# A change to a kernel

A Trainium2 kernel in raw Bass. Each change is traced through the code before it is run; then its result is given, and at the end why.

## The inputs

From the reference program:

~~~python
D_MODEL = 1024
BATCH = 1
SEQ = 256
DEPTH = 1
DEC_BATCH = 1
DEC_SEQ = 64
PAST_LEN = 256
CHUNK = 64
QBLOCK = 128
RMS_EPS = 1e-6
SSM_GROUPS = 32
SSM_GROUP_CH = 16
SSM_WIDTH = SSM_GROUPS * SSM_GROUP_CH
SSM_STATE = 64
DT_MIN = 0.001
DT_MAX = 0.1
MLA_HEADS = 8
QK_NOPE = 64
QK_ROPE = 32
QK_HEAD = QK_NOPE + QK_ROPE
V_HEAD = 64
Q_LORA = 384
KV_LORA = 256
ROPE_BASE = 10000.0
MLA_WIDTH = MLA_HEADS * V_HEAD
MEM_TOKENS = 256
MEM_HEADS = 4
MEM_HEAD = 128
MEM_WIDTH = MEM_HEADS * MEM_HEAD
N_BRANCHES = 3
IN_WIDTH = SSM_WIDTH + Q_LORA + KV_LORA + QK_ROPE + MEM_WIDTH + N_BRANCHES * D_MODEL
N_EXPERT_GROUPS = 4
EXPERTS_PER_GROUP = 8
N_EXPERTS = N_EXPERT_GROUPS * EXPERTS_PER_GROUP
TOP_K_IN_GROUP = 2
EXPERT_FF = 256
kernel_name = "hybrid_s5_mla_memxattn_hiermoe_stream_step"
~~~

The reference program's inputs, by name, type and shape:

~~~text
x_prompt: float32 [1, 256, 1024]
x_sample: float32 [1, 64, 1024]
cache_mla_ckv: float32 [1, 1, 256, 256]
cache_mla_kpe: float32 [1, 1, 256, 32]
cache_ssm_re: float32 [1, 1, 32, 64]
cache_ssm_im: float32 [1, 1, 32, 64]
cache_mem_k: float32 [1, 1, 256, 4, 128]
cache_mem_v: float32 [1, 1, 256, 4, 128]
mem_prompt: float32 [1, 256, 1024]
g_attn: float32 [1, 1024]
w_in: float32 [1, 1024, 4768]
ssm_a_re: float32 [1, 32, 64]
ssm_a_im: float32 [1, 32, 64]
ssm_log_dt: float32 [1, 32]
ssm_b_re: float32 [1, 32, 64, 16]
ssm_b_im: float32 [1, 32, 64, 16]
ssm_c_re: float32 [1, 32, 16, 64]
ssm_c_im: float32 [1, 32, 16, 64]
ssm_d: float32 [1, 512]
w_glu: float32 [1, 512, 2048]
g_qlat: float32 [1, 384]
w_uq: float32 [1, 384, 768]
g_kvlat: float32 [1, 256]
w_ukv: float32 [1, 256, 1024]
g_qn: float32 [1, 96]
g_kn: float32 [1, 96]
w_o_mla: float32 [1, 512, 1024]
g_mem: float32 [1, 1024]
w_mem_kv: float32 [1, 1024, 1024]
g_mqn: float32 [1, 128]
g_mkn: float32 [1, 128]
w_o_mem: float32 [1, 512, 1024]
w_out: float32 [1, 1024, 1024]
g_ffn: float32 [1, 1024]
w_rg: float32 [1, 1024, 4]
b_rg: float32 [1, 4]
w_re: float32 [1, 1024, 32]
b_re: float32 [1, 4, 8]
w_e1: float32 [1, 32, 1024, 256]
w_e3: float32 [1, 32, 1024, 256]
w_e2: float32 [1, 32, 256, 1024]
~~~

## The kernel

This version passes the check below. Parts that the changes do not touch are left out, as marked.

~~~python
import math
from contextlib import ExitStack
import numpy as np
import concourse.bass as bass
from concourse import mybir
F32 = mybir.dt.float32
I32 = mybir.dt.int32
ALU = mybir.AluOpType
ACT = mybir.ActivationFunctionType
AX = mybir.AxisListType
D = 1024
KD = D // 128
SEQ, DEC, PAST, MEMT = 256, 64, 256, 256
TOK = SEQ + DEC
TILES = [(0, 128), (128, 128), (256, 64)]
NT = len(TILES)
# ... lines 17 to 27 left out
NE, FF = NG * EPG, 256
B = 32
PAIRS, TEAM = NE // 2, 128 // B
TEAMS = NE // TEAM
# ... lines 32 to 79 left out
CHUNKS = [("u0", KD, 256), ("u1", KD, 256), ("qm0", KD, 256), ("qm1", KD, 256), ("mk0", KD, 256),
# ... lines 81 to 96 left out
CHUNK_NO = {c[0]: n for n, c in enumerate(CHUNKS)}
# ... lines 98 to 102 left out
KQ_UNITS = [("k", j, half) for j in range(5) for half in (0, 1)] + [("q", t, half) for t in range(NT) for half in (0, 1)]
NORM_LAG, KQ_LAG, KQ_BUFS = 1, 4, 5
RING = 5
STATES = 5
def across(unit):
    _, t, _, nh = unit
# ... lines 109 to 159 left out
        for _ in range(n):
# ... lines 161 to 239 left out
LAST_WOUT = [("wout", 2, 0), ("wout", 2, 1), ("wout", 0, 2)]
SUMS = [(2, (0, 1)), (0, (0,)), (0, (1,)), (1, (0,)), (1, (1,))]
# ... lines 242 to 261 left out
UNIT_NO = {k: n for n, (k, _) in enumerate(UNITS)}
# ... lines 263 to 280 left out
NORM_HEADS = {"x": 1, "m": 1, "ql": 1, "ck": 1, "qm": MH, "mk": MH, "kq": 4, "f": 1}
def norm_rows(key):
# ... lines 283 to 285 left out
    if kind == "kq":
        what, j, _ = KQ_UNITS[n]
# ... lines 288 to 292 left out
    def mark(self, ins, sem=None, by=1):
# ... lines 294 to 300 left out
def build(nc, a, o, scratch):
    ctx = ExitStack()
    with ctx:
# ... lines 304 to 315 left out
        (qT,), _ = place(at0, ("qT", [128, H, TOK]))
        (X,), _ = place(at0, ("X", [128, NT, D]))
        (cst, halves), at2 = place(at1, ("cst", [128, NCONST]), ("halves", [128, 4]))
        (sums, rstd, means), at3 = place(at2, ("sums", [128, len(NORMS), 4]), ("rstd", [128, len(NORMS), 4]), ("means", [128, len(NORMS), 4]))
        (hid, hidT, WG, tmp, rid_ov), _ = place(at2, ("hid", [128, 2, 128]), ("hidT", [128, 2, 128]), ("WG", [128, TOK]), ("tmp", [128, NT, 128]),
                                          ("rid_ov", [128, 2, NT]))
        (ovcmp,), ov_end = place(at2 + size(hid.shape) + size(hidT.shape) + size(WG.shape), ("ovcmp", [1, NOV, NE]))
# ... lines 323 to 325 left out
        (bbar, btmp), _ = place(at4, ("bbar", [128, 2, GP, CH]), ("btmp", [128, 4, GP, CH]))
        (KQ, ropet), _ = place(at4, ("KQ", [128, KQ_BUFS, 4, QK]), ("ropet", [128, 2, 2, 4, ROPE]))
        (gateB, turnt), turnt_end = place(at4, ("gateB", [128, KD, TOK]), ("turnt", [128, 2, 2, SEQ // 2]))
        (tab1, gx), gx_end = place(at3, ("tab1", [128, 2, TOK]), ("gx", [128, KD]))
        assert turnt_end <= at5 and gx_end <= at4
        (h2,), _ = place(at4, ("h2", [128, NT, D]))
        (qlat, ckv), at6 = place(at5, ("qlat", [128, NT, QL]), ("ckv", [128, 5, KVL + ROPE]))
        (gateA,), _ = place(at5, ("gateA", [128, KD, TOK]))
        (Ek, ncmp, jcmp, cnt, tp), _ = place(
            at5, ("Ek", [128, 3, NT, NE]), ("ncmp", [128, NE, NJ]), ("jcmp", [128, 2, NT, NJ]), ("cnt", [128, 4, NE]),
            ("tp", [128, 2, NT, NE]))
        (yT,), _ = place(at5 + size([128, 2, D // 2]), ("yT", [128, KD, 128]))
        (yb, xg, S, Sg, xT), at_routes = place(at5, ("yb", [128, 2, D // 2]), ("xg", [128, D]), ("S", [128, NT, 128]), ("Sg", [128, NT, 128]),
# ... lines 339 to 349 left out
        (rs, ridg, ovf, ovi), routes_end = place(at_routes, ("rs", [128, 24, NT]), ("ridg", [128, 2, NT, TEAMS]), ("ovf", [1, 2, OV_TEAMS * TEAM]),
# ... lines 351 to 355 left out
        (mkT, qmT), _ = place(at8 + 22528, ("mkT", [128, 2, MH, MEMT]), ("qmT", [128, MH, TOK]))
        (ckT, qlT, V, kT), _ = place(at8, ("ckT", [128, 2, 576]), ("qlT", [128, 3, TOK]), ("V", [128, 5, 512]), ("kT", [128, H, 576]))
        (braw, bpad, craw, cpad), at10 = place(at9, ("braw", [128, 2, GP, CH]), ("bpad", [128, 2, GP, 2, CH]), ("craw", [128, 2, 4, ST]),
                                            ("cpad", [128, 2, 4, 2, ST]))
        (P, PT), _ = place(at9, ("P", [128, 3, 512]), ("PT", [128, 2, 512]))
        (early,), at11 = place(at10, ("early", [128, NEARLY]))
        (trig, wB, wC, rotA, rotB, hS, tab0), at12 = place(
            at11, ("trig", [128, 2, GP, BASE]), ("wB", [128, 2, 4, 128]), ("wC", [128, 2, 4, 128]),
            ("rotA", [128, 2, TOK]), ("rotB", [128, 2, TOK]), ("hS", [128, STATES, 2, TOK]), ("tab0", [128, 2, TOK]))
        tabs = (tab0, tab1)
        (finrow,), _ = place(at11, ("finrow", [GP, 4, 128]))
        (hT, oTmem, oTmla), at13 = place(at12, ("hT", [128, KD, TOK]), ("oTmem", [128, 4, TOK]), ("oTmla", [128, 4, TOK]))
        (gsmall,), _ = place(at12 + size(hT.shape) + size(oTmem.shape), ("gsmall", [128, QL + KVL + 2 * QK + 2 * MD]))
        late = max(at13, at8 + 4 * 16384 + 5 * 8192)
        (uT, gelu, mtmp, mergedT, *W), at14 = place(late, ("uT", [128, 4, TOK]), ("gelu", [128, 2, TOK]), ("mtmp", [128, 2, TOK]),
                                                    ("mergedT", [128, KD, TOK]), *[(f"W{i}", [128, WSLOT]) for i in range(WSLOTS)])
        gsig = gelu
        (crossed0,), crossed_end = place(at4 + size(bbar.shape) + size(btmp.shape), ("crossed0", [128, 2, TOK]))
        (crossed1,), _ = place(late + size(uT.shape) + size(gelu.shape), ("crossed1", [128, 2, TOK]))
# ... lines 375 to 377 left out
        (s5raw, dtraw), _ = place(late + 10240, ("s5raw", [GP, 5, 128]), ("dtraw", [GP, 2]))
        E13, E2 = [None] * UPS, [None] * DOWNS
        at = at8
        for kind, n in (("up", 0), ("up", 1), ("down", 0), ("down", 1), ("up", 2), ("up", 3), ("down", 2), ("down", 3), ("down", 4)):
            if kind == "up":
                (E13[n],), at = place(at, (f"E13_{n}", [128, 2, KD, FF]))
            else:
# ... lines 385 to 390 stand in the diff
        AB, ROWS, Y = LAST_RANKS, 5, 6
        HT = slice(256, 384)
        SUM = dict(zip(SUMS, [UNIT_NO[key] % RING for key in (LAST_WOUT[NT - 1], ("yT", 2, 0), ("yT", 2, 1), ("route", 2))] + [YB]))
        assert len({AB, ROWS, Y, *SUM.values()}) == 8
        def const(name, rows_=128):
            x, y = CONST[name] if name in CONST else EARLY[name]
            return (cst if name in CONST else early)[0:rows_, x:y]
# ... lines 398 to 402 left out
        g_qn, g_kn = gsmall[:, o1:o1 + QK], gsmall[:, o1 + QK:o1 + 2 * QK]
        g_mq, g_mk = gsmall[:, o1 + 2 * QK:o1 + 2 * QK + MD], gsmall[:, o1 + 2 * QK + MD:]
        names = """x0_loaded x1_loaded x2_loaded x_again gx_loaded params_loaded ident_loaded const_loaded early_loaded warm_ready gains_loaded mem_loaded s5_loaded cache_loaded
            gffn_loaded router_loaded psum_full emptied_act emptied_dve sums_ready rstd_ready h_ready mem_ready
            s5_raw_ready s5_scaled s5_mag_ready s5_reduced s5_sin_ready s5_den s5_rden s5_padded s5_angles s5_trig turn_tables
            bu_full bu_free h_state y_full y_skipped y_square y_inner y_tanh z_ready finals_copied finals_full
            finals_out ql_ready ck_ready qm_ready mk_ready scores_max sums_inverted shares_ready kq_ready gcol_ready gcol_loaded merged h2_ready
# ... lines 410 to 416 stand in the diff
        down_loaded = [sem(f"down_loaded{i}") for i in range(DOWNS)]
        def bank(key):
            return PS[:, UNIT_NO[key] % RING, :]
        def emptied_at(n):
            who = UNITS[n][1]
            return s["emptied_" + who], sum(1 for _, w in UNITS[:n + 1] if w == who)
        def chunk(name, kt, cols):
            return W[SLOT_OF[CHUNK_NO[name]]][:, 0:kt * cols].rearrange("p (k n) -> p k n", k=kt)
        def chunk_view(name):
            _, kt, cols = CHUNKS[CHUNK_NO[name]]
# ... lines 427 to 465 left out
        def _(sp):
            st = Steps(sp, None)
            stored = []
            def store(dst, src):
                stored.append(st.mark(sp.dma_start(dst, src), s["stored"], 16))
# ... lines 471 to 511 left out
            for n in range(2):
                r = slice(128 * n, 128 * n + 128)
# ... lines 514 to 541 left out
            def load_up(e):
                for k0, k1 in ((0, KD),) if e < NE - 1 else ((0, LAST_K), (LAST_K, KD)):
                    for n in range(2):
                        sp.dma_start(E13[e % UPS][:, n, k0:k1, :], e13_src[n][:, e, k0:k1, :])                            .then_inc(up_loaded[e % UPS] if k0 == 0 else s["last_up_loaded"], 16)
            def load_down(e):
                for j0, j1 in ((0, 2),) if e < NE - 1 else ((0, 1), (1, 2)):
                    sp.dma_start(E2[e % DOWNS][:, j0:j1, :], e2_src[:, e, j0:j1, :])                        .then_inc(down_loaded[e % DOWNS] if j0 == 0 else s["last_down_loaded"], 16)
# ... lines 549 to 582 left out
            for n, (sem_, value) in enumerate(((s["first_gates"], 1), (s["ab_full"], 1))):
# ... lines 584 to 605 left out
            with sp.If(teams > 0):
                sp.wait_ge(s["y_mm"], PAIRS)
                with sp.Fori(0, OV_TEAMS) as i:
                    sp.wait_ge(s["ov_done"], i + 1)
# ... lines 610 to 615 left out
                sp.wait_ge(s["ov_done"], OV_TEAMS + 1)
            for n, (t, cs) in enumerate(SUMS):
                f, rows_ = TILES[t]
# ... lines 619 to 625 left out
        def _(pe):
            mm = nc.tensor.matmul
# ... lines 628 to 726 left out
            def s5_turn(q):
# ... lines 728 to 734 left out
                mm(PS[:, BU + 1, 0:TOK], wB[x:x + 32, 1, t, :], crossed(t)[x:x + 32], start=True, stop=True).then_inc(s["bu_full"], 1)
# ... lines 736 to 753 left out
            def attention(kind, units, step, m):
# ... lines 755 to 759 left out
                    _, t, h0, heads = units[m]
# ... lines 761 to 836 left out
            def branch(kind, d):
                groups = groups_of(kind)
                g = max(g for g, (d0, _) in enumerate(groups) if d0 <= d)
# ... lines 840 to 854 left out
            for kind, *which in MIDDLE:
                if kind in ("mem", "mla"):
                    attention(kind, MEM_UNITS if kind == "mem" else MLA_UNITS, *which)
                elif kind in run:
                    run[kind](*which)
                elif kind.startswith(("gate", "out")):
                    branch(kind, *which)
                elif kind in CHUNK_NO:
                    projection(kind, *which)
                elif kind == "last_y":
# ... lines 865 to 879 left out
            def route(t):
# ... lines 881 to 885 left out
                for k in range(KD):
                    ins = mm(out[0:n, 0:NG + NE], yT[:, k, 0:n], wr[:, k, :], start=(k == 0), stop=(k == KD - 1))
                end(ins)
            both = Ek[:, 2]
            def first_ranks():
                pe.wait_ge(s["onehot_ready"], 1)
                pe.wait_ge(s["const_loaded"], 16)
                mm(PS[:, YB, 0:NE], const("upper"), both[:, 0, :], start=True, stop=True).then_inc(s["rank_full"], 1)
            def next_ranks():
                pe.wait_ge(s["onehot_ready"], 2)
                mm(PS[:, YB, NE:2 * NE], const("upper"), both[:, 1, :], start=True, stop=False)
                mm(PS[:, YB, NE:2 * NE], const("ones"), both[:, 0, :], start=False, stop=True).then_inc(s["rank_full"], 1)
                for t in range(NT - 1):
                    mm(PS[:, LAST_RANKS, 0:2 * NE], const("ones"), both[:, t:t + 1, :].broadcast_to([128, 2, NE]), start=(t == 0), stop=False)
            def last_ranks():
                pe.wait_ge(s["onehot_ready"], NT)
                mm(PS[:, LAST_RANKS, 0:NE], const("upper", DEC), both[0:DEC, 2, :], start=False, stop=False)
                mm(PS[:, LAST_RANKS, NE:2 * NE], const("ones", DEC), both[0:DEC, 2, :], start=False, stop=True).then_inc(s["rank_full"], 1)
            def warming(out, cols):
                mm(PS[:, out, 0:cols], ident, h2[:, 0, 0:cols], start=True, stop=True)
            def seed(n):
                t, cs = SUMS[n]
                rows_ = TILES[t][1]
                for c in cs:
                    r = 64 * c if len(cs) > 1 else 0
                    ins = mm(PS[r:r + rows_, SUM[SUMS[n]], :], ident[0:rows_, 0:rows_], X[0:rows_, t, 512 * c:512 * c + 512],
                             start=True, stop=False)
                return ins
# ... lines 914 to 936 stand in the diff
                    f, n = TILES[t]
                    token_major((kind, g, t), use(f"wout{g}"), 0, 128 * DGROUPS[g][1], mergedT, f, n, KD,
                                s["merged"] if (kind, g, t) == TAIL[0] else None)
                elif kind == "yT":
                    if which[0] == NT - 1:
                        choose_first(0, 0)
                    rows_turned(*which)
# ... lines 944 to 962 left out
            pe.wait_ge(s["emptied_dve"], sum(1 for _, w in UNITS if w == "dve"))
            pe.wait_ge(s["emptied_act"], sum(1 for _, w in UNITS if w == "act"))
            def row_transposes(h, bank_, full):
                for k in range(4):
                    ins = nc.tensor.transpose(PS[:, bank_, 128 * k:128 * k + 128], xg[:, 4 * h + k::KD], ident)
                ins.then_inc(full, 1)
            def x_transposes(g, h):
                if h == 0:
                    pe.wait_ge(s["rows_ready"], 2 * g + 2)
                elif g > 0:
                    pe.wait_ge(s["xt_ready"], 2 * g + 1)
                row_transposes(h, ROWS if g > 0 else ROWS + h, s["xt_full"])
            def weight_transposes(full):
                for t, (f, n) in enumerate(TILES):
                    ins = nc.tensor.transpose(PS[:, ROWS, f:f + n], Sg[0:n, t, :], ident[0:n, 0:n])
                ins.then_inc(full, 1)
# ... lines 979 to 981 left out
            def up(p):
# ... lines 983 to 985 left out
                for k in range(KD):
                    if k == 4:
                        pe.wait_ge(s["xt_ready"], 2 * (p // 2) + 2)
                    if (p, k) == (PAIRS - 1, LAST_K):
                        pe.wait_ge(s["last_up_loaded"], 32)
                    ins = up_products(k, [(2 * p + n) % UPS for n in range(2)], 64 * (p % 2))
                ins.then_inc(s["ab_full"], 1)
            def first_up():
                for e in range(2):
                    pe.wait_ge(up_loaded[e], 32)
                for m, (full, x_half) in enumerate(((s["first_gates"], True), (s["ab_full"], False))):
                    for k in range(KD):
                        if x_half and k % 4 == 0:
                            pe.wait_ge(s["xt_ready"], k // 4 + 1)
                        ins = up_products(k, range(2), 0, slice(m, m + 1))
                    ins.then_inc(full, 1)
            def up_products(k, slots, place_, which=slice(0, 2)):
                for n, slot in enumerate(slots):
                    for j in range(2):
                        r = 64 * n + B * j
                        ins = mm(PS[r:r + B, AB, 128 * which.start:128 * which.stop], xT[:, k, place_ + B * n:place_ + B * n + B],
# ... lines 1007 to 1014 left out
            def down(p):
# ... lines 1016 to 1018 left out
                if p > 0:
                    pe.wait_ge(s["y_dve"], p)
                    pe.wait_ge(s["y_act"], p)
                second = (s["last_down_loaded"], 16) if p == PAIRS - 1 else None
                down_products([(2 * p + n) % DOWNS for n in range(2)], p % 2, second).then_inc(s["y_mm"], 1)
            def down_products(slots, par, second=None):
                for j in range(2):
                    if j == 1 and second is not None:
                        pe.wait_ge(*second)
                    for c in range(2):
                        for n, slot in enumerate(slots):
                            r = 64 * c + B * n
                            ins = mm(PS[r:r + B, Y, :], hidT[:, par, 64 * n + B * j:64 * n + B * j + B],
                                     E2[slot][:, j, 512 * c:512 * c + 512], start=(j == 0), stop=(j == 1))
                return ins
            def sum_products(n, first, last):
                t, cs = SUMS[n]
                f, rows_ = TILES[t]
                for c in cs:
                    r = 64 * c if len(cs) > 1 else 0
                    ins = mm(PS[r:r + rows_, SUM[SUMS[n]], :], WG[:, f:f + rows_], yb[:, c, :], start=first, stop=last)
                return ins
            def add_team(g, ns):
                for n in ns:
                    if n == 0:
# ... lines 1044 to 1059 stand in the diff
                    up(p)
# ... lines 1061 to 1067 stand in the diff
                elif p % 2 == 1 and p < PAIRS - 1:
                    x_transposes(p // 2 + 1, 0)
                if p % 2 == 0:
                    spread(p // 2)
# ... lines 1072 to 1083 stand in the diff
                    pe.wait_ge(s["ov_gated"], i + 1)
                    pe.wait_ge(s["ov_xt_ready"], 2 * i + 2)
                    weight_transposes(s["ov_weights_full"])
                    pe.wait_ge(s["ov_w"], 16 * 3 * TEAM * i + 16 * 3 * TEAM)
                    for h in range(2):
                        for k in range(KD):
                            ins = up_products(k, [2 * h, 2 * h + 1], 64 * h)
# ... lines 1091 to 1099 left out
                    for n in range(len(SUMS)):
                        sum_products(n, True, True).then_inc(s["ov_sum_full"], 1)
        @block.scalar
        def _(act):
            st = Steps(act, s["act_step"])
            fn = nc.scalar.activation
            junk_at = [None] * 4
            def full(key):
                act.wait_ge(s["psum_full"], UNIT_NO[key] + 1)
                return bank(key)
            def empty(dst, src, func=ACT.Copy, **kw):
                return st.mark(fn(dst, src, func, **kw), s["emptied_act"])
            def empty_rows(dst, src, n):
                parts = column_parts(n, dst.free_size())
                return [st.mark(fn(dst[:, part], src[r:r + n, 0:part.stop - part.start], ACT.Copy),
                                s["emptied_act"] if part.stop == dst.free_size() else None) for r, part in parts]
            def sumsq(key, srcs, *after):
                n = norm_rows(key)
                st.after(*after)
                for h, src in enumerate(srcs):
# ... lines 1120 to 1124 left out
                    ins = fn(junk[0:n, 256 * q:256 * q + w], src, ACT.Square, accum_out=sums[0:n, NORM_NO[key], h:h + 1])
# ... lines 1126 to 1132 left out
            for t, (f, n) in enumerate(TILES):
                src = full(("xT", t, 1))
                for k in range(4):
                    ins = fn(hT[:, 4 + k, f:f + n], src[:, k * n:k * n + n], ACT.Copy, scale=gx[:, 4 + k:5 + k])
                    st.mark(ins, s["emptied_act"] if k == 3 else None)
            act.wait_ge(s["s5_loaded"], 16 * 5)
            fn(s5raw[:, 4, :].rearrange("q (g p) -> q g p", g=2), dtraw[:, :, None].broadcast_to([GP, 2, ST]),
               ACT.Exp).then_inc(s["s5_raw_ready"], 1)
            def s5_functions():
                act.wait_ge(s["s5_scaled"], 1)
                fn(s5tmp[:, 2, :], s5tmp[:, 0, :], ACT.Exp).then_inc(s["s5_mag_ready"], 1)
                act.wait_ge(s["s5_reduced"], 1)
                fn(s5tmp[:, 5, :], s5tmp[:, 4, :], ACT.Sin).then_inc(s["s5_sin_ready"], 1)
                fn(s5tmp[:, 6, :], s5tmp[:, 4, :], ACT.Sin, scale=0.5).then_inc(s["s5_sin_ready"], 1)
            for m in range(4):
                src = full(("u", m))
                for r in (0, 64):
                    st.mark(fn(crossed(m)[r:r + 64], src[64 - r:128 - r, 0:TOK], ACT.Copy))
                empty(uT[:, m, :], src[:, 0:TOK])
                if m == 0:
                    empty(s5par[:].rearrange("p n q -> p (n q)"), full("par")[:, 0:5 * GP])
# ... lines 1154 to 1159 left out
            for t in range(2):
                for g in range(2):
                    empty(memT[:, 4 * g:4 * g + 4, 128 * t:128 * t + 128],
                          full(("memT", t, g)).rearrange("p (k n) -> p k n", k=4))
            def projection(name, t):
                what, c = name[0:2], int(name[2:] or 0)
                src = full((name, t))
# ... lines 1167 to 1174 left out
                elif what == "kv":
# ... lines 1176 to 1181 left out
            def s5_operand(n):
                src = full(("s5T", n))
                if n == 1:
                    for r in (0, 64):
                        ins = fn(wB[r:r + 64, 1].rearrange("p t s -> p (t s)"), src[64 - r:128 - r], ACT.Copy)
# ... lines 1187 to 1189 left out
            def memory_keys(src, kt):
                empty(mkT[:, src, :, 128 * kt:128 * kt + 128], full(("mkT", src, kt)).rearrange("p (h n) -> p h n", h=MH))
# ... lines 1192 to 1194 left out
            def attention(kind, units, step, m):
# ... lines 1196 to 1204 left out
                _, nh = across(units[m])
                kb = key_blocks(units[m])
                nk = sum(kb)
                if step == "W":
                    act.wait_ge(s["sums_inverted"], unit0 + m + 1)
                    for h in range(nh):
                        p = P[:, m % 3, nk * h:nk * h + nk]
                        ins = fn(p, p, ACT.Copy, scale=soft[:, (unit0 + m) % 4, 2, h:h + 1])
                    ins.then_inc(s["shares_ready"], 1)
                if step == "S":
                    src = full((kind, "S", m))
# ... lines 1216 to 1218 left out
                    for h in range(nh):
                        ins = fn(P[0:n, m % 3, nk * h:nk * h + nk], src[0:n, nk * h:nk * h + nk], ACT.Exp,
                                 bias=soft[0:n, w, 0, h:h + 1], scale=scale, accum_out=soft[0:n, w, 1, h:h + 1])
                        st.mark(ins, s["emptied_act"] if h == nh - 1 else None)
                elif step == "PT":
                    src = full((kind, "PT", m))
                    if kb[-1] == 128:
                        empty(PT[:, m % 2, 0:n * nh * len(kb)], src[:, 0:n * nh * len(kb)])
                    else:
                        whole = n * (len(kb) - 1)
                        st.mark(fn(PT[:, m % 2, 0:whole], src[:, 0:whole], ACT.Copy))
                        empty(PT[0:kb[-1], m % 2, whole:whole + n], src[0:kb[-1], whole:whole + n])
            def query_latents(t):
                f, n = TILES[t]
                if t == 0:
                    act.wait_ge(s["stored"], 16 * 10)
                empty(qlT[:, :, f:f + n], full(("qlT", t))[:, 0:3 * n].rearrange("p (k n) -> p k n", k=3))
            def key_latents(j):
                f, n = KEYS[j]
                empty(ckT[:, :, f:f + n], full(("ckT", j))[:, 0:2 * n].rearrange("p (k n) -> p k n", k=2))
            def latents_up(m):
                what, j, half = KQ_UNITS[m]
                src = full(("kq", m))
# ... lines 1242 to 1244 left out
                if what == "k":
                    n = KEYS[j][1]
                    ms = [st.mark(fn(dst[0:n, :, NOPE:], ckv[0:n, j, None, KVL:].broadcast_to([n, 4, ROPE]), ACT.Copy))]
                    vals = V[0:n, j, 256 * half:256 * half + 256].rearrange("p (h d) -> p h d", h=4)
                    for r, hs in column_parts(n, 4):
                        nh = hs.stop - hs.start
                        view = src[r:r + n, 0:nh * (NOPE + VH)].rearrange("p (h d) -> p h d", h=nh)
                        ms.append(st.mark(fn(dst[0:n, hs, 0:NOPE], view[:, :, 0:NOPE], ACT.Copy)))
                        st.mark(fn(vals[:, hs], view[:, :, NOPE:], ACT.Copy), s["emptied_act"] if hs.stop == 4 else None)
# ... lines 1254 to 1258 left out
            def heads_transposed(m):
# ... lines 1260 to 1265 left out
                empty(dst[0:QK, 4 * half:4 * half + 4, f:f + n],
                      full(("kqT", m))[0:QK, 0:4 * n].rearrange("p (h n) -> p h n", h=4), scale=gain)
            def last_states():
                act.wait_ge(s["finals_full"], 1)
                st.mark(fn(finrow[:].rearrange("q n p -> q (n p)"), PS[0:GP, BU, :], ACT.Copy), s["finals_out"])
            def y_squared(t):
# ... lines 1272 to 1274 left out
                fn(gelu[:, t % 2, :], uT[:, t, :], ACT.Square).then_inc(s["y_square"], 1)
            def y_tanh(t):
                act.wait_ge(s["y_inner"], t + 1)
                fn(gelu[:, t % 2, :], gelu[:, t % 2, :], ACT.Tanh, scale=math.sqrt(2 / math.pi)).then_inc(s["y_tanh"], 1)
            run = {"mkT": memory_keys, "qmT": memory_queries, "qlT": query_latents, "ckT": key_latents, "kq": latents_up,
                   "kqT": heads_transposed, "s5T": s5_operand, "finals": last_states, "z0": y_squared, "z2": y_tanh}
            for kind, *which in MIDDLE:
                if kind[0:3] in ("mem", "mla"):
                    attention(kind[0:3], MEM_UNITS if kind[0:3] == "mem" else MLA_UNITS, *which)
                elif kind in run:
                    run[kind](*which)
                elif kind.startswith("gate"):
                    if (kind, which[0]) == ("gateA", 0):
                        act.wait_ge(s["stored"], 16 * 10)
                    dst = {"A": gateA, "B": gateB, "C": mergedT}[kind[-1]]
                    empty(dst[:, which[0], :], full((kind, which[0]))[:, 0:TOK], ACT.Tanh, scale=0.5)
                elif kind in CHUNK_NO:
                    projection(kind, *which)
            for d in range(KD):
                src = full(("glug", d))
                if d >= 2:
                    act.wait_ge(*emptied_at(UNIT_NO["gluv", d - 2]))
                empty(gsig[:, d % 2, :], src[:, 0:TOK], ACT.Tanh, scale=0.5)
            for t, (f, n) in enumerate(TILES):
                act.wait_ge(*emptied_at(UNIT_NO[LAST_WOUT[t]]))
                sumsq(("f", t), [X[0:n, t, :]])
                for g in range(2):
                    empty(yT[:, 4 * g:4 * g + 4, 0:n], full(("yT", t, g))[:, 0:4 * n].rearrange("p (k n) -> p k n", k=4))
            act.wait_ge(s["logits_in"], 1)
            fn(ex4[:, 1], ex4[:, 0], ACT.Exp).then_inc(s["logits_exp"], 1)
            act.wait_ge(s["logits_in"], 2)
            fn(rs[:, 5, :], rs[:, 4, :], ACT.Exp).then_inc(s["logits_exp"], 1)
            xT_flat = xT[:].rearrange("p k n -> p (k n)")
            def row_copies(g):
                for h in range(2):
                    act.wait_ge(s["rows_full"], 2 * g + h + 1)
                    if g > 0 and h == 0:
                        act.wait_ge(s["xt_full"], 2 * g)
                    fn(xg[:, 512 * h:512 * h + 512], PS[:, ROWS + h, :], ACT.Copy).then_inc(s["rows_ready"], 1)
            def x_copy(g, h):
                act.wait_ge(s["xt_full"], 2 * g + h + 1)
                if g > 0 and h == 0:
                    act.wait_ge(s["ab_full"], 2 * g)
                fn(xT_flat[:, 512 * h:512 * h + 512], PS[:, ROWS if g > 0 else ROWS + h, :], ACT.Copy).then_inc(s["xt_ready"], 1)
            def weight_copy(g):
                act.wait_ge(s["weights_full"], g + 1)
# ... lines 1321 to 1326 stand in the diff
                if p >= 2:
                    act.wait_ge(s["ht_full"], p - 1)
# ... lines 1329 to 1334 stand in the diff
                    act.wait_ge(s["sum_full"], len(SUMS) * (p // 2))
                fn(yb[64 * (p % 2):64 * (p % 2) + 64, 1, :], PS[64:128, Y, :], ACT.Copy).then_inc(s["y_act"], 1)
            def rows_out(n):
                t, cs = SUMS[n]
                rows_ = TILES[t][1]
                if 1 in cs:
                    act.wait_ge(s["sum_full"], len(SUMS) * (TEAMS - 1) + n + 1)
                    r = 64 * (len(cs) - 1)
                    fn(X[0:rows_, t, 512:D], PS[r:r + rows_, SUM[SUMS[n]], :], ACT.Copy).then_inc(s["rows_out_act"], 1)
# ... lines 1344 to 1346 left out
            for p in range(PAIRS):
# ... lines 1348 to 1350 left out
                elif p < PAIRS - 1:
# ... lines 1352 to 1354 left out
                if p % 2 == 1 and p < PAIRS - 1:
# ... lines 1356 to 1358 left out
            for n in range(len(SUMS)):
                rows_out(n)
            with act.If(teams > 0):
                with act.Fori(0, OV_TEAMS) as i:
                    act.wait_ge(s["ov_rows_full"], 2 * i + 2)
                    for h in range(2):
                        fn(xg[:, 512 * h:512 * h + 512], PS[:, ROWS + h, :], ACT.Copy).then_inc(s["ov_rows_ready"], 1)
                    act.wait_ge(s["ov_xt_full"], 2 * i + 2)
                    for h in range(2):
                        fn(xT_flat[:, 512 * h:512 * h + 512], PS[:, ROWS + h, :], ACT.Copy).then_inc(s["ov_xt_ready"], 1)
                    act.wait_ge(s["ov_weights_full"], i + 1)
                    fn(WG[:], PS[:, ROWS, 0:TOK], ACT.Copy).then_inc(s["ov_weights_ready"], 1)
                    for h in range(2):
                        act.wait_ge(s["ov_ab"], 2 * i + h + 1)
                        fn(hid[:, h, :], PS[:, AB, 0:128], ACT.Tanh, scale=0.5).then_inc(s["ov_tanh"], 1)
        @block.vector
        def _(dve):
            st = Steps(dve, s["dve_step"])
            V_ = nc.vector
            def full(key):
# ... lines 1379 to 1387 left out
            def scaled_heads(rows_, key, heads, gain, ready):
                n = norm_rows(key)
                r = norm(key)
                for h in range(heads):
                    ins = V_.scalar_tensor_tensor(rows_[:, h, :], rows_[:, h, :], r[:, h:h + 1], gain[0:n], ALU.mult, ALU.mult)
# ... lines 1393 to 1400 left out
            def x_copy(t):
                f, n = TILES[t]
                src = full(("xT", t, 0))[:, 0:4 * n].rearrange("p (k n) -> p k n", k=4)
# ... lines 1404 to 1494 left out
            def attention(kind, units, step, m):
                unit0 = 0 if kind == "mem" else len(MEM_UNITS)
                w = soft[:, (unit0 + m) % 4]
                _, nh = across(units[m])
# ... lines 1499 to 1655 left out
            def homes(ts, ranks):
# ... lines 1657 to 1663 left out
                choose(at_home, range(ts.start, ts.stop))
# ... lines 1665 to 1675 left out
            def choose(x, tiles):
                for t in tiles:
                    at_ = st.mark(first_places(t, x))
                st.after(at_)
                for t in tiles:
                    ins = all_places(t, x)
                    if t < tiles[-1]:
                        st.mark(ins)
                ins.then_inc(s["chosen"], 1)
            def weigh(x):
                for k in range(2):
                    for t in range(NT):
                        at_ = st.mark(gated_places(k, t, x))
                st.after(at_)
                all_gated().then_inc(s["gated"], 1)
            only = [slice(t, t + 1) for t in range(NT)]
# ... lines 1692 to 1716 left out
            normed(2, slice(0, 512))
            homes(only[2], PS[:, LAST_RANKS, 0:NE])
            normed(2, slice(512, D))
# ... lines 1720 to 1725 left out
            weigh(at_home)
            st.mark(V_.tensor_tensor(ridg[:], wide(home, TEAMS), const("teams")[:, None, None, :].broadcast_to([128, 2, NT, TEAMS]),
# ... lines 1728 to 1735 left out
            link(of_expert(ex2, excl[:, None, None, :], slice(0, NT)))
# ... lines 1737 to 1743 left out
            def overflow_teams():
# ... lines 1745 to 1755 left out
                dve.sem_inc(s["ov_done"], 1)
            def hidden(p):
                dve.wait_ge(s["tanh_ready"], p + 1)
                hidden_products(p % 2, s["dve_moe"], p, s["hid_ready"])
# ... lines 1760 to 1762 left out
                dve.wait_ge(half, n + 1)
                V_.tensor_tensor(h, h, ab[:, 128:256], ALU.mult).then_inc(ready, 1)
            def hid_copy(p):
                par = p % 2
                dve.wait_ge(s["ht_full"], p + 1)
                if p >= 2:
                    dve.wait_ge(s["y_mm"], p - 1)
# ... lines 1770 to 1785 stand in the diff
                if 0 in cs:
# ... lines 1787 to 1799 stand in the diff
                rows_out(n)
            with dve.If(teams > 0):
                dve.wait_ge(s["rows_out_dve"], 3)
                dve.wait_ge(s["rows_out_act"], 3)
                with dve.Fori(0, OV_TEAMS) as i:
                    dve.wait_ge(s["ov_done"], i + 1)
                    x = rid_ov[:, :, :, None]
                    for t in range(NT):
                        first_places(t, x).then_inc(s["ov_step"], 1)
                    dve.wait_ge(s["ov_step"], OV_STEPS * i + 3)
                    for t in range(NT):
                        all_places(t, x).then_inc(s["ov_chosen"], 1)
                    for k in range(2):
                        for t in range(NT):
                            gated_places(k, t, x).then_inc(s["ov_step"], 1)
                    dve.wait_ge(s["ov_step"], OV_STEPS * i + 9)
                    all_gated().then_inc(s["ov_gated"], 1)
                    V_.tensor_scalar(rid_ov[:], rid_ov[:], 128.0, None, ALU.subtract).then_inc(s["ov_step"], 1)
                    for h in range(2):
                        dve.wait_ge(s["ov_tanh"], 2 * i + h + 1)
                        hidden_products(h, s["ov_half"], 2 * i + h, s["ov_hid"])
# ... lines 1821 to 1823 left out
                        V_.tensor_copy(yb[64 * h:64 * h + 64, 0, :], PS[0:64, Y, :]).then_inc(s["ov_step"], 1)
                        V_.tensor_copy(yb[64 * h:64 * h + 64, 1, :], PS[64:128, Y, :]).then_inc(s["ov_y_dve"], 1)
                    dve.wait_ge(s["ov_step"], OV_STEPS * i + OV_STEPS)
                    dve.wait_ge(s["ov_y_dve"], 2 * i + 2)
                    for n, (t, cs) in enumerate(SUMS):
                        dve.wait_ge(s["ov_sum_full"], len(SUMS) * i + n + 1)
                        rows_ = TILES[t][1]
                        for c in cs:
                            r = 64 * c if len(cs) > 1 else 0
                            x = X[0:rows_, t, 512 * c:512 * c + 512]
                            V_.tensor_tensor(x, x, PS[r:r + rows_, SUM[t, cs], :], ALU.add).then_inc(s["ov_added"], 1)
                    dve.wait_ge(s["ov_added"], (len(SUMS) + 1) * i + len(SUMS) + 1)
                    dve.sem_inc(s["ov_done"], 1)
        @block.gpsimd
        def _(pool):
            st = Steps(pool, s["pool_step"])
# ... lines 1840 to 1842 left out
            def norms(first, last):
                for n in range(first, last):
                    key = NORMS[n]
                    rows_, heads = norm_rows(key), NORM_HEADS[key[0]]
                    pool.wait_ge(s["sums_ready"], n + 1)
                    link(g_.tensor_scalar(means[0:rows_, n, 0:heads], sums[0:rows_, n, 0:heads], 1.0 / NORM_WIDTH[key[0]], EPS, ALU.mult, ALU.add))
                    g_.tensor_tensor(rstd[0:rows_, n, 0:heads], means[0:rows_, n, 0:heads], halves[0:rows_, 0:heads], ALU.pow)\
# ... lines 1850 to 1906 left out
            def turn_tables(q):
# ... lines 1908 to 1920 left out
                g_.tensor_copy(T[:, :, SEQ:TOK], T[:, :, 0:DEC]).then_inc(s["turn_tables"], 1)
# ... lines 1922 to 1955 left out
~~~

## The check

Each version is built for the chip and then run in the instruction-level simulator with its race detector on. The run must end, and the outputs must be finite and agree with the reference within bounds. A version can fail by a data race, a semaphore race, a deadlock, NaN or inf, wrong values, a read of memory that it has not written, or a refusal by the build. The simulator fills memory that was never written with NaN and refuses most reads of bytes that still belong to an earlier tile.

## Change 1, to the kernel above

~~~diff
--- before.py
+++ after.py
@@ -385,6 +385,7 @@
                 (E2[n],), at = place(at, (f"E2_{n}", [128, 2, D]))
         (E2[6],), _ = place(at0, ("E2_6", [128, 2, D]))
         (E2[5], E13[4], E13[5], E13[6]), at15 = place(late, ("E2_5", [128, 2, D]), *[(f"E13_{n}", [128, 2, KD, FF]) for n in (4, 5, 6)])
+        y_last, WG_last = xg[:, 0:512], xg[0:64, 512:512 + TOK]
         PS = ctx.enter_context(nc.psum_tensor("PS", [128, 8, 512], F32))
         BU, YB = 5, 7
         LAST_RANKS = len(UNITS) % RING
@@ -410,7 +411,7 @@
             router_ready logits_in logits_exp onehot_ready rank_full chosen ov_ready gated rows_full rows_ready weights_full weights_ready xt_full xt_ready
             ab_full tanh_ready hid_ready ht_full ht_ready y_mm y_dve y_act sum_full seeded rows_out_dve rows_out_act
             ov_w ov_chosen ov_gated ov_rows_full ov_rows_ready ov_weights_full ov_weights_ready ov_xt_full ov_xt_ready ov_ab ov_tanh ov_hid ov_ht_full ov_ht_ready ov_y_mm ov_y_dve ov_sum_full
-            ov_added ov_step ov_done stored pe_passed act_step dve_step pool_step dve_moe ov_half last_up_loaded last_down_loaded first_gates""".split()
+            ov_added ov_step ov_done stored pe_passed act_step dve_step pool_step dve_moe ov_half y_last last_up_loaded last_down_loaded first_gates""".split()
         s = {n: sem(n) for n in names}
         chunk_loaded = [sem(f"chunk_loaded{i}") for i in range(WSLOTS)]
         up_loaded = [sem(f"up_loaded{i}") for i in range(UPS)]
@@ -914,23 +915,24 @@
             def tile_rows(banks, t, c):
                 n = TILES[t][1]
                 return mm(PS[:, banks + c, :], S[0:n, t, :], h2[0:n, t, 512 * c:512 * c + 512], start=(t == 0), stop=(t == NT - 1))
-            def rows_done(banks, full):
-                for c in range(2):
-                    for t in range(NT):
-                        ins = tile_rows(banks, t, c)
-                    ins.then_inc(full, 1)
+            def rows_done(c, full):
+                for t in range(NT):
+                    ins = tile_rows(ROWS, t, c)
+                ins.then_inc(full, 1)
             def choose_first(t, c):
                 pe.wait_ge(s["chosen"], t + 1)
                 pe.wait_ge(s["h2_ready"], t + 1 + (c if t == NT - 1 else 0))
                 ins = tile_rows(ROWS, t, c)
                 if t == NT - 1:
                     ins.then_inc(s["rows_full"], 1)
-            def choose(g):
-                pe.wait_ge(s["chosen"], g + NT)
-                pe.wait_ge(s["weights_ready"], g)
-                pe.wait_ge(s["y_dve"], 2 * g - 1)
-                pe.wait_ge(s["y_act"], 2 * g - 1)
-                rows_done(ROWS, s["rows_full"])
+            def choose(g, c):
+                if c == 0:
+                    pe.wait_ge(s["chosen"], g + NT)
+                    pe.wait_ge(s["weights_ready"], g)
+                else:
+                    pe.wait_ge(s["y_dve"], 2 * g - 1)
+                    pe.wait_ge(s["y_act"], 2 * g - 1)
+                rows_done(c, s["rows_full"])
             for kind, *which in TAIL:
                 if kind == "wout":
                     g, t = which
@@ -1044,16 +1046,33 @@
                         pe.wait_ge(s["weights_ready"], g + 1)
                         pe.wait_ge(s["y_dve"], 2 * g + 2)
                         pe.wait_ge(s["y_act"], 2 * g + 2)
-                    sum_products(n, False, g == TEAMS - 1).then_inc(s["sum_full"], 1)
+                    sum_products(n, False, False).then_inc(s["sum_full"], 1)
+            def add_first_pair():
+                pe.wait_ge(s["weights_ready"], TEAMS + 1)
+                pe.wait_ge(s["y_dve"], PAIRS - 1)
+                pe.wait_ge(s["y_act"], PAIRS - 1)
+                for t, cs in SUMS:
+                    f, rows_ = TILES[t]
+                    for c in cs:
+                        r = 64 * c if len(cs) > 1 else 0
+                        mm(PS[r:r + rows_, SUM[t, cs], :], WG[0:64, f:f + rows_], yb[0:64, c, :], start=False, stop=False)
+            def add_last_pair():
+                pe.wait_ge(s["y_last"], 2)
+                for t, cs in SUMS:
+                    f, rows_ = TILES[t]
+                    for c in cs:
+                        r, k = 64 * c if len(cs) > 1 else 0, slice(64 * c, 64 * c + 64)
+                        ins = mm(PS[r:r + rows_, SUM[t, cs], :], (WG if c else WG_last)[k, f:f + rows_], y_last[k, :], start=False, stop=True)
+                    ins.then_inc(s["sum_full"], 1)
             x_transposes(0, 0)
             x_transposes(0, 1)
             for p in range(PAIRS):
                 if p == PAIRS - 1:
                     pe.wait_ge(s["ov_ready"], 2)
                     teams = pe.value_load(ovi[0:1, OV_TEAMS * TEAM:], min_val=0, max_val=OV_TEAMS)
-                    pe.wait_ge(s["weights_ready"], TEAMS)
-                    for _ in range(2):
-                        warming(ROWS, 512)
+                    add_first_pair()
+                elif p % 2 == 1:
+                    choose(p // 2 + 1, 0)
                 if p == 0:
                     first_up()
                 else:
@@ -1061,7 +1080,7 @@
                 if p > 0 and p % 2 == 0:
                     add_team(p // 2 - 1, range(3))
                 elif p % 2 == 1 and p < PAIRS - 1:
-                    choose(p // 2 + 1)
+                    choose(p // 2 + 1, 1)
                 hid_transpose(p)
                 if p > 0 and p % 2 == 0:
                     add_team(p // 2 - 1, range(3, len(SUMS)))
@@ -1072,12 +1091,13 @@
                 down(p)
                 if p % 2 == 1 and p < PAIRS - 1:
                     x_transposes(p // 2 + 1, 1)
-            add_team(TEAMS - 1, range(len(SUMS)))
+            add_last_pair()
             with pe.If(teams > 0):
                 with pe.Fori(0, OV_TEAMS) as i:
                     pe.wait_ge(s["ov_chosen"], NT * i + NT)
                     pe.sem_inc(s["pe_passed"], 1)
-                    rows_done(ROWS, s["ov_rows_full"])
+                    for c in range(2):
+                        rows_done(c, s["ov_rows_full"])
                     pe.wait_ge(s["ov_rows_ready"], 2 * i + 2)
                     for h in range(2):
                         row_transposes(h, ROWS + h, s["ov_xt_full"])
@@ -1321,6 +1341,9 @@
                 if g > 0:
                     act.wait_ge(s["sum_full"], len(SUMS) * g)
                 fn(WG[:], PS[:, ROWS, 0:TOK], ACT.Copy).then_inc(s["weights_ready"], 1)
+                if g == TEAMS - 1:
+                    act.wait_ge(s["xt_full"], 2 * TEAMS)
+                    fn(WG_last, PS[64:128, ROWS, 0:TOK], ACT.Copy).then_inc(s["weights_ready"], 1)
             def gate(p):
                 par = p % 2
                 act.wait_ge(s["ab_full"], p + 1)
@@ -1329,6 +1352,9 @@
                 fn(hid[:, par, :], PS[:, AB, 0:128], ACT.Tanh, scale=0.5).then_inc(s["tanh_ready"], 1)
             def y_copy(p):
                 act.wait_ge(s["y_mm"], p + 1)
+                if p == PAIRS - 1:
+                    fn(y_last[:, 256:512], PS[:, Y, 256:512], ACT.Copy).then_inc(s["y_last"], 1)
+                    return
                 if p == 0:
                     act.wait_ge(s["ov_ready"], 2)
                 if p >= 2 and p % 2 == 0:
@@ -1770,16 +1796,19 @@
                 V_.tensor_copy(hidT[:, par, :], PS[:, AB, HT]).then_inc(s["ht_ready"], 1)
             def y_copy(p):
                 dve.wait_ge(s["y_mm"], p + 1)
+                if p == PAIRS - 1:
+                    V_.tensor_copy(y_last[:, 0:256], PS[:, Y, 0:256]).then_inc(s["y_last"], 1)
+                    return
                 if p >= 2 and p % 2 == 0:
                     dve.wait_ge(s["sum_full"], len(SUMS) * (p // 2))
                 V_.tensor_copy(yb[64 * (p % 2):64 * (p % 2) + 64, 0, :], PS[0:64, Y, :]).then_inc(s["y_dve"], 1)
-            def next_team(g):
+            def next_places(g):
                 dve.wait_ge(s["rows_full"], 2 * g)
+                choose(ridg[:, :, :, g:g + 1], range(NT))
+            def next_weights(g):
                 dve.wait_ge(s["weights_full"], g)
                 dve.wait_ge(s["gated"], g)
-                x = ridg[:, :, :, g:g + 1]
-                choose(x, range(NT))
-                weigh(x)
+                weigh(ridg[:, :, :, g:g + 1])
             def rows_out(n):
                 t, cs = SUMS[n]
                 rows_ = TILES[t][1]
@@ -1787,13 +1816,15 @@
                     dve.wait_ge(s["sum_full"], len(SUMS) * (TEAMS - 1) + n + 1)
                     V_.tensor_copy(X[0:rows_, t, 0:512], PS[0:rows_, SUM[SUMS[n]], :]).then_inc(s["rows_out_dve"], 1)
             for p in range(PAIRS):
-                if p % 2 == 1 and p < PAIRS - 1:
-                    next_team(p // 2 + 1)
                 hidden(p)
                 hid_copy(p)
                 if p == 0:
                     overflow_teams()
+                if p % 2 == 0 and p < PAIRS - 2:
+                    next_places(p // 2 + 1)
                 y_copy(p)
+                if p % 2 == 0 and p < PAIRS - 2:
+                    next_weights(p // 2 + 1)
             dve.wait_ge(s["ov_ready"], 2)
             teams = dve.value_load(ovi[0:1, OV_TEAMS * TEAM:], min_val=0, max_val=OV_TEAMS)
             for n in range(len(SUMS)):
~~~

### Trace

1. The hunks in order.
 - Hunk 1 adds `y_last` = xg[:, 0:512] and `WG_last` = xg[0:64, 512:832], with no new bytes.
 - Hunk 2 adds the semaphore `y_last`.
 - Hunk 3 splits `rows_done` and `choose` by half c (bank ROWS=5, or ROWS+1=6=Y).
 - Hunk 4 makes `add_team` never stop a group, adds `add_first_pair` and `add_last_pair`, moves `choose(g, 0)` ahead of `up(p)`, and drops two warming matmuls.
 - Hunk 5 puts `choose(g, 1)` after `up(p)`.
 - Hunk 6 replaces the last `add_team` and adapts the overflow loop.
 - Hunk 7 gives `weight_copy(7)` a second copy and increment.
 - Hunk 8 gives ScalarE's `y_copy(15)` columns 256:512 of bank Y.
 - Hunk 9 gives VectorE's `y_copy(15)` columns 0:256 of bank Y, and splits `next_team`.
 - Hunk 10 moves the DVE calls.

2. Constants: NE=32, B=32, so PAIRS=16, TEAM=4, TEAMS=8. ROWS=5, Y=6, YB=7.

3. Is bank 5 free when `choose(g, 0)` writes it? At p=1, g=1, it waits `chosen` >= 4 and `weights_ready` >= 1. The bank last held the weights of `spread(0)` from p=0, whose reader is `fn(WG[:], PS[:, ROWS, 0:TOK]...)`, which increments weights_ready. At p=13, g=7, it waits weights_ready 7, the copy of `spread(6)`. The wait closes this.

4. Is bank 6 free for `choose(g, 1)`? It waits y_dve and y_act >= 2g-1 = p, so both copies of down(p-1) are done. Rows_full still rises to 2g+1 and 2g+2, and `x_transposes(g, 0)` waits rows_ready 2g+2 before down(p) overwrites bank 6. Closed.

5. Can S be overwritten early? `next_places(g)` runs on DVE at p=2g-2 after `rows_full` >= 2g. For g=1 the value 2 comes from team 0; for g=7, at p=12, the value 14 comes from `choose(6, 1)` at p=11. The PE waits for chosen g+3 only at p=2g-1. There is no cycle: the DVE reaches `next_places` after `hid_copy(p)`, and PE needs nothing from it to reach down(p).

6. Can Sg be overwritten early? `next_weights(g)` waits `weights_full` >= g, given by spread(g-1) at p=2g-2, ahead of down(2g-2), which the preceding `y_copy` awaits. `gated` >= g is the DVE's own earlier count. The helper bodies `first_places` and `all_gated` are left out, so whether `first_places` now overwrites something `all_gated` still reads is not visible. The same kind of adjacency stands between `choose` and `weigh` in the old `next_team`. Nothing printed makes it a fault.

7. Who writes `WG_last` before it is read? ScalarE waits `xt_full` >= 16. `x_transposes(7, 0)` and `(7, 1)` are issued at p=13, giving 16, so xg has no readers left. The source PS[64:128, ROWS, 0:320] is the spread(7) result. PE does not write bank 5 again, since p=15 runs neither `choose` nor `spread` and the warming is gone. Weights_ready reaches 9 and `add_first_pair` waits `TEAMS + 1` = 9. Closed.

8. Does the PE wait at p=15 form a cycle? Before up(15) it needs y_dve >= 15 and y_act >= 15, from the copies of pair 14. The DVE does `y_copy(14)` before `hidden(15)`, so it does not need up(15). ScalarE's loop body is partly left out (lines 1348 to 1358), so its order of `gate(15)` and `y_copy(14)` cannot be read. No cycle is shown.

9. Are the last products the right ones? `down` puts half c in partitions 64c to 64c+63 of bank Y, with expert n at 64c+32n. Pair 15 formerly went to yb[64:128], meeting WG[64:128]. For c=1 the new code pairs WG[64:128] with y_last[64:128]. For c=0 it pairs WG_last[0:64], a copy of weight rows 64:128, with y_last[0:64]. Both operands share partitions. Pair 14 is WG[0:64] with yb[0:64]. The stationary operand has 64 partitions each time, and the sums are complete.

10. Do counts at the end hold? `add_team` reaches 7 × 5 = 35, and `add_last_pair` adds 5. `rows_out(n)` waits 35 + n + 1, as emitted. `add_first_pair` adds no increments. Y_dve and y_act stop at 15, and no printed wait asks for 16; lines 1091 to 1099 are left out. Semaphore y_last gets one increment per engine, and the wait is for 2, which only both can meet.

11. Can different row tiles meet in one bank? For SUMS (2, (0,1)), c=0 uses input rows 0:64 and output partitions 0:64, while c=1 uses rows 64:128 and outputs 64:128. The Trainium skill on PSUM records the measured error for row tiles in one bank × quadrant; here the quadrants differ. In the other banks the pair-14 product is separated from the last by the wait on y_last, behind down(15). No failure follows.

12. Is xg safe for `y_last` itself? Both writers wait `y_mm` >= 16. Down(15)'s matmul follows the xg transposes on PE, and matmuls complete in order. In the overflow loop, ScalarE overwrites xg only after `ov_rows_full`, which PE raises after `add_last_pair`. The SBUF bytes of 0:256, 256:512 and 512:832 are disjoint. Closed.

13. What about reading bank Y at p=15? ScalarE: `act.wait_ge(s["y_mm"], p + 1)`, then `fn(y_last[:, 256:512], PS[:, Y, 256:512], ACT.Copy)`. VectorE: `dve.wait_ge(s["y_mm"], p + 1)`, then `V_.tensor_copy(y_last[:, 0:256], PS[:, Y, 0:256])`. Both are released by the same value, 16. Both touch all 128 partitions, hence all four quadrants, of bank 6. Columns 0:256 and 256:512 of fp32 are bytes 0:1024 and 1024:2048 of one 2 KiB bank.

14. Does anything order the two reads? Neither engine waits on the other between y_mm and its copy. ScalarE's `y_last` increment is awaited by PE only, and DVE's likewise. Earlier work could delay one engine, but no wait makes that certain.

15. Does the old form differ? It read PS[0:64, Y, :] on VectorE and PS[64:128, Y, :] on ScalarE: quadrants 0 and 1 against 2 and 3. `rows_out` for (2, (0,1)) keeps that split, and the other sums use one bank per half. The Trainium skill on PSUM says two different engines on one bank × quadrant at once collide even when both only read and the columns are disjoint, raising PSUM_COLLISION and returning wrong data. The column split removes exactly the separation that made the old pair legal.

16. Weighing: the schedule changes, weights, sums and counts hold on the printed lines. The one fault is the pair of unordered reads of bank 6 in all quadrants at p=15, met on every run because both engines are released by the same semaphore value. The forecast is a PSUM bank conflict between ScalarE and VectorE. The remaining doubt is whether the race detector counts two reads as a conflict.

Verdict before the run: it fails with a data race (chance of passing: 36 in 100).

### Result

The version failed with a data race.

~~~text
PsumBankConflict: PSUM bank conflict (core 0): Activation READ(PS) and the earlier DVE READ(PS) both use PSUM bank 6, partitions 0-31, and nothing orders them: the earlier instruction is DVE instruction #804 and engine Activation is only synchronized with DVE instructions through #803.
Prior Instruction I-5899 : DVE TensorCopy wait:S[y_mm]>=16 out=[dt.float32@xg_84_set:[[1024, 128], [1, 256]]] in=[dt.float32@PS_set+3072:[[4096, 128], [1, 256]]]  update:S[y_last]++1
[cut]
~~~

## Trying a fix

Steps 13 to 15 found this fault. The printed DVE TensorCopy, I-5899, is `y_copy(15)` released by `y_mm` >= 16; Activation's unordered read is its counterpart on bank 6 = Y, partitions 0-31 being the shared quadrant named. The repair restores the partition split.

~~~diff
--- before.py
+++ after.py
@@ -1354,5 +1354,5 @@
                 act.wait_ge(s["y_mm"], p + 1)
                 if p == PAIRS - 1:
-                    fn(y_last[:, 256:512], PS[:, Y, 256:512], ACT.Copy).then_inc(s["y_last"], 1)
+                    fn(y_last[64:128, :], PS[64:128, Y, :], ACT.Copy).then_inc(s["y_last"], 1)
                     return
                 if p == 0:
@@ -1798,5 +1798,5 @@
                 dve.wait_ge(s["y_mm"], p + 1)
                 if p == PAIRS - 1:
-                    V_.tensor_copy(y_last[:, 0:256], PS[:, Y, 0:256]).then_inc(s["y_last"], 1)
+                    V_.tensor_copy(y_last[0:64, :], PS[0:64, Y, :]).then_inc(s["y_last"], 1)
                     return
                 if p >= 2 and p % 2 == 0:
~~~

VectorE now reads quadrants 0 and 1 of bank 6 and ScalarE quadrants 2 and 3. Together they still fill `y_last`, and each increments its semaphore once, so the wait for 2 holds. VectorE's wider write ends at column 512, where `WG_last` begins. What remains is a second fault behind the first, chiefly in left-out lines: ScalarE's loop order, or the helpers that the split of `next_team` moved. Chance of passing: 86 in 100.

The patched version passed the check.

The patched version passed, though it was not run on a chip. The patch cures the fault: the two copies stay unordered, but no longer share a quadrant of bank 6, and `y_last` receives the same contents. No wait is added; only the column split is given up. The pass shows no second fault, so the forecast's doubt about left-out lines did not come true in the simulator.

## Why change 1 failed

The rule that decides the case comes from the Trainium skill's PSUM page: two engines on one bank and 32-partition quadrant at the same time conflict, even when both only read and their columns are disjoint. Before the change `PS[0:64, Y, :]` on VectorE and `PS[64:128, Y, :]` on ScalarE kept the quadrants apart. By that page a chip is harmed if such reads overlap in time: PSUM_COLLISION and wrong data. Their overlap on a chip was not run.

The trace in hindsight. The forecast before the first run was right, and steps 13 to 15 decided it. Step 16 goes too far with "met on every run": step 14 itself allows that earlier work delays one engine. What holds on every run is that no order exists. Step 7's "PE does not write bank 5 again" holds only up to the overflow loop, whose `rows_done` writes that bank; PE gets there only after `add_first_pair` has waited for both weight copies, so the step's conclusion stands. The result settles step 16's doubt whether the checker counts two reads as a conflict. Steps 6, 8 and 10 met left-out lines (helper bodies, ScalarE's loop, the overflow waits); the patched version clears them in the simulator only, and the overflow waits only if that run took the `teams > 0` arm.

To carry over. When a PSUM evacuation is shared between ScalarE and VectorE without an order between them, check that the split is by 32-partition quadrant or by bank. Disjoint columns do not separate two accesses that share a bank and a quadrant, even when both are reads. The same check applies to any unordered accesses by two of TensorE, ScalarE and VectorE.
